# A change to a kernel

A Trainium2 kernel in raw Bass. Each change is traced through the code before it is run; then its result is given, and at the end why.

## The inputs

From the reference program:

~~~python
D_MODEL = 1024
BATCH = 1
SEQ = 512
DEPTH = 2
DEC_BATCH = 8
DEC_SEQ = 8
PAST_LEN = 256
PAGE_SIZE = 128
N_MIXERS = 2
N_A_LAYERS = (DEPTH + 1) // 2
N_B_LAYERS = DEPTH // 2
A_HEADS = 8
A_KDIM = 128
A_VDIM = 256
A_QK_WIDTH = A_HEADS * A_KDIM
A_V_WIDTH = A_HEADS * A_VDIM
A_CHUNK = 32
B_GROUPS = ((128, 1), (512, 4), (2048, 16))
B_HEADS_PER_GROUP = 4
B_HEAD_DIM = 128
B_N_HEADS = len(B_GROUPS) * B_HEADS_PER_GROUP
B_WIDTH = B_N_HEADS * B_HEAD_DIM
B_QBLOCK = 128
ROPE_THETA = 10000.0
EPS = 1e-6
kernel_name = 'hgrn2_dilated_swa_adaln_decode_step'
_drawn_inputs = setup_inputs
def setup_inputs(seed: int = 0) -> dict:
    key = jax.random.key(seed)
    ks = jax.random.split(key, 24)
    nrm = jax.random.normal
    f32 = jnp.float32
    Hg, hd = B_HEADS_PER_GROUP, B_HEAD_DIM
    return {
        'x_prompt': nrm(ks[0], (BATCH, SEQ, D_MODEL), f32),
        'x_sample': nrm(ks[1], (DEC_BATCH, DEC_SEQ, D_MODEL), f32),
        'state_hgrn': 0.5 * nrm(ks[2], (N_A_LAYERS, DEC_BATCH, A_HEADS, A_KDIM, A_VDIM), f32),
        'cache_kv_w128': nrm(ks[3], (N_B_LAYERS, DEC_BATCH, min(128, PAST_LEN), 2, Hg, hd), f32),
        'cache_kv_w512': nrm(ks[4], (N_B_LAYERS, DEC_BATCH, min(512, PAST_LEN), 2, Hg, hd), f32),
        'cache_kv_w2048': nrm(ks[5], (N_B_LAYERS, DEC_BATCH, min(2048, PAST_LEN), 2, Hg, hd), f32),
        'c_prompt': nrm(ks[6], (BATCH, D_MODEL), f32),
        'c_sample': nrm(ks[7], (DEC_BATCH, D_MODEL), f32),
        'norm_w': 1.0 + 0.01 * nrm(ks[8], (DEPTH, D_MODEL), f32),
        'ada_w': 0.5 * D_MODEL ** -0.5 * nrm(ks[9], (DEPTH, D_MODEL, 3 * D_MODEL), f32),
        'ada_b': 0.01 * nrm(ks[10], (DEPTH, 3 * D_MODEL), f32),
        'a_lower_bounds': 0.1 * nrm(ks[11], (DEPTH, A_QK_WIDTH), f32),
        'a_w_in': D_MODEL ** -0.5 * nrm(ks[12], (N_A_LAYERS, D_MODEL, 2 * A_QK_WIDTH + 2 * A_V_WIDTH), f32),
        'a_b_f': 0.1 * nrm(ks[13], (N_A_LAYERS, A_QK_WIDTH), f32),
        'a_g_norm_w': 1.0 + 0.01 * nrm(ks[14], (N_A_LAYERS, A_VDIM), f32),
        'a_w_out': A_V_WIDTH ** -0.5 * nrm(ks[15], (N_A_LAYERS, A_V_WIDTH, D_MODEL), f32),
        'b_w_in': D_MODEL ** -0.5 * nrm(ks[16], (N_B_LAYERS, D_MODEL, 4 * B_WIDTH), f32),
        'b_q_norm_w': 1.0 + 0.01 * nrm(ks[17], (N_B_LAYERS, B_HEAD_DIM), f32),
        'b_k_norm_w': 1.0 + 0.01 * nrm(ks[18], (N_B_LAYERS, B_HEAD_DIM), f32),
        'b_w_out': B_WIDTH ** -0.5 * nrm(ks[19], (N_B_LAYERS, B_WIDTH, D_MODEL), f32),
    }
def setup_inputs(seed=0):
    import zlib
    import numpy as np
    out = dict(_drawn_inputs(seed))
    spreads = {}
    factors = {'cache_kv_w128': 5.913,
     'cache_kv_w512': 8.0,
     'cache_kv_w2048': 8.0,
     'norm_w': 5.781,
     'a_g_norm_w': 8.0,
     'b_q_norm_w': 8.0,
     'b_k_norm_w': 8.0,
     'a_b_f': 3.167}
    for name, (base, spread) in spreads.items():
        noise = np.random.default_rng([zlib.crc32(name.encode()), seed]).standard_normal(out[name].shape)
        drawn = base * np.exp(spread * noise) if base else spread * noise
        out[name] = __import__('jax').numpy.asarray(drawn.astype(out[name].dtype))
    for name, factor in factors.items():
        out[name] = (out[name] * factor).astype(out[name].dtype)
    return out
~~~

## The kernel

This version passes the check below. Parts that the changes do not touch are left out, as marked.

~~~python
from contextlib import ExitStack
import numpy as np
import concourse.bass as bass
from concourse import mybir
F32 = mybir.dt.float32
F32R = mybir.dt.float32r
U8 = mybir.dt.uint8
ALU = mybir.AluOpType
ACT = mybir.ActivationFunctionType
AX_X = mybir.AxisListType.X
P = 128
D = 1024
KD = D // P
TP = 512
DB, DS = 8, 8
TS = DB * DS
T = TP + TS
HT = T // 2
HP = TP // 2
HS = HP + TS
NC_ = DB + 1
PAST = 256
EPS = 1e-6
AH, ADK, ADV = 8, 128, 256
QKW, VW = AH * ADK, AH * ADV
CH = TP // P
LEVELS = (1, 2, 4, 8, 16, 32, 64)
MASKED = 5
BL = 32
NB = CH + 1
XS = 8
BH, BHD = 12, 128
# ... lines 33 to 41 left out
TICKETS = 6
def perm(ap):
    return ap.rearrange("p (i q r) -> p r q i", q=4, r=4)
def quarters(ap):
    return ap.rearrange("p (r q i) -> p r q i", r=4, q=4)
# ... lines 47 to 92 left out
class Count:
    def __init__(self, eng, sem):
        self.eng, self.sem, self.n = eng, sem, 0
    def __call__(self, ins):
        self.n += 1
        ins.then_inc(self.sem, 1)
        self.eng.wait_ge(self.sem, self.n)
def program(nc, I, O):
    with ExitStack() as ctx:
        def sb(name, shape, dt=F32, stack=ctx):
            return stack.enter_context(nc.sbuf_tensor(name, shape, dt))
        def sem(name):
            return ctx.enter_context(nc.semaphore(name))
# ... lines 106 to 108 left out
        h_hi = sb("h_hi", [P, KD, T + TS], F32R)
        h_lo = sb("h_lo", [P, KD, T], F32R)
        h_flat = [h[:].rearrange("p k t -> p (k t)") for h in (h_hi, h_lo)]
        in_place = ExitStack()
        oz_low = sb("oz_low", [P, 2 * AH, T], F32R, stack=in_place)
# ... lines 114 to 116 left out
        ones = sb("ones", [P, P])
        eps = sb("eps", [P, 1])
        ada = sb("ada", [P, 2, 3 * KD, NC_])
# ... lines 120 to 128 left out
        amp = sb("amp", [P, KD, NC_])
        xpark = nc.dram_tensor("xpark", (P, KD * T), F32, kind="Internal").ap()
        PJ = ctx.enter_context(nc.psum_tensor("PJ", [P, 4, 512], F32))
        X = ctx.enter_context(nc.psum_tensor("X", [P, 4, 512], F32))
# ... lines 133 to 140 left out
        raw_split = sem("raw_split")
        raw_used = sem("raw_used")
        hi_done = sem("hi_done")
        pj_ready = sem("pj_ready")
        pj_read = [sem("pj_read0"), sem("pj_read1")]
# ... lines 146 to 149 left out
        n_sq, n_ms, n_r, n_xr, n_lo = (sem(f"n_{x}") for x in "sq ms r xr lo".split())
# ... lines 151 to 176 left out
        ss_ready, ss_mask, ss_max, ss_exp = sem("ss_ready"), sem("ss_mask"), sem("ss_max"), sem("ss_exp")
        cs_in, ws_exp, ps_scaled = sem("cs_in"), sem("ws_exp"), sem("ps_scaled")
        pts_ready, pts_read, os1_ready, os1_read, vc_used = (
            sem(x) for x in "pts_ready pts_read os1_ready os1_read vc_used".split())
# ... lines 181 to 186 stand in the diff
        pre_in, pre_used = [sem(f"pre_in{i}") for i in range(4)], sem("pre_used")
        sq_sum, n_xs, n_hs = sem("sq_sum"), sem("n_xs"), sem("n_hs")
        zeros_done = sem("zeros_done")
        tiles_ready, half_used = sem("tiles_ready"), sem("half_used")
        oh_done, ol_done = sem("oh_done"), sem("ol_done")
        stream = []
        def cols(w, k0, nk, c0, width):
            return w[k0 * P:(k0 + nk) * P, c0:c0 + width].rearrange("(k p) c -> p k c", p=P)
        def piece(key, w, k0, nk, c0, width, freed):
            stream.append((key, cols(w, k0, nk, c0, width), nk, width, freed))
        aw, ow, adaw = I["a_w_in"][0], I["a_w_out"][0], I["ada_w"]
        count = {"split": 0, "used": 0}
        def split_piece(key, w, k0, nk, c0, width, ticket):
            count["split"] += 1
            split_no[key] = (count["split"] - 1, ticket)
            piece(key, w, k0, nk, c0, width, (raw_split, count["split"]))
# ... lines 203 to 205 left out
        split_no = {}
# ... lines 207 to 224 left out
        OUT0 = TICKETS * AH
# ... lines 226 to 268 left out
        def parts_of(key):
            i = split_no[key][0] % SPLITS
            nk, width = stream[index[key]][2:4]
            return [w[:, i, 0:nk * width].rearrange("p (k c) -> p k c", k=nk) for w in (w_hi, w_lo)]
        def split_hi(key):
            act = nc.scalar
            i = split_no[key][0]
            arrived(act, key)
            if i >= SPLITS:
# ... lines 278 to 283 stand in the diff
            size = stream[n][2] * stream[n][3]
            act.activation(w_hi[:, i % SPLITS, 0:size], raw[:, n % RAWS, 0:size], ACT.Copy).then_inc(hi_done, 1)
        def split_lo(key):
            dve = nc.vector
            i, n = split_no[key][0], index[key]
            dve.wait_ge(hi_done, i + 1)
            size = stream[n][2] * stream[n][3]
            dve.tensor_tensor(w_lo[:, i % SPLITS, 0:size], raw[:, n % RAWS, 0:size],
                              w_hi[:, i % SPLITS, 0:size].bitcast(F32), ALU.subtract).then_inc(raw_split, 1)
        def wait_read(eng, t):
            eng.wait_ge(pj_read[t % 2], t // 2 + 1)
        def begin(t):
            if t >= 2:
                wait_read(nc.tensor, t - 2)
            return t % 2
        def pj(t, n=HT):
            return PJ[:, 2 * (t % 2):2 * (t % 2) + 2, 0:n]
        def halves(ap):
            return ap.rearrange("p (e n) -> p e n", e=2)
        def project_T(t, key, ks=range(KD), cut=HT):
            nc.tensor.wait_ge(raw_split, split_no[key][0] + 1)
            s = begin(t) if 0 in ks else t % 2
            wh, wl = parts_of(key)
            for k in ks:
                for i, (a, b) in enumerate(((wh, h_hi), (wh, h_lo), (wl, h_hi))):
                    for e in range(2):
                        n0, n1 = (0, cut) if e == 0 else (cut, T)
                        last = nc.tensor.matmul(PJ[:, 2 * s + e, 0:n1 - n0], a[:, k, :], b[:, k, n0:n1],
                                                start=(k == 0 and i == 0), stop=(k == KD - 1 and i == 2))
            if KD - 1 in ks:
                last.then_inc(pj_ready, 1)
# ... lines 315 to 319 left out
        def project_rows(t, keys, tiles, out_of, between=None):
            begin(t)
            for tile in tiles:
                for k in range(KD):
                    if k % 4 == 0:
                        nc.tensor.wait_ge(raw_split, split_no[keys[k // 4]][0] + 1)
# ... lines 326 to 329 left out
                if tile == tiles[-1]:
                    last.then_inc(pj_ready, 1)
                if between:
                    between(tile)
        def low_half(n, src, dst):
            nc.scalar.activation(dst, src[TS:P], ACT.Copy).then_inc(low_out, 1)
        def add_halves(n, src, low, out):
# ... lines 337 to 340 left out
            nc.vector.tensor_tensor(out, *parts, ALU.add).then_inc(pj_read[1], 1)
# ... lines 342 to 373 left out
        def read_ada(layer, m0, m1, src):
            nc.vector.tensor_tensor(ada[:, layer, m0:m1, :], src,
                                    adab[:, layer, m0:m1].unsqueeze(2).to_broadcast([P, m1 - m0, NC_]),
                                    ALU.add).then_inc(ada_done, 1)
        def read_ada_chunk(chain, c):
            nc.vector.wait_ge(adt_done, c + 1)
            groups = ada_banks[c // 11].rearrange("p (m q n) -> p m n q", q=4, n=32)
            chain(nc.vector.tensor_reduce(out=adsum[:], in_=groups[:, :, 0:NC_, :], axis=AX_X, op=ALU.add))
            read_ada(c // 6, c % 6 * 4, c % 6 * 4 + 4, adsum[:])
        def make_amp(layer, k0, k1):
            nc.vector.scalar_tensor_tensor(out=amp[:, k0:k1], in0=ada[:, layer, KD + k0:KD + k1, :], scalar=1.0,
                                           in1=normw[:, layer, k0:k1].unsqueeze(2).to_broadcast([P, k1 - k0, NC_]),
                                           op0=ALU.add, op1=ALU.mult).then_inc(amp_done, 1)
# ... lines 387 to 449 stand in the diff
            pe = nc.tensor
            if n < 3:
                pe.wait_ge(sq_sum, n + 1)
            else:
                pe.wait_ge(n_sq, n + 4)
            slot = (0, 2, 0, 2, 3)[n]
            for e in range(2):
                last = pe.matmul(X[:, e, 0:HT], ones[:], nsq[:, slot, e * HT:(e + 1) * HT], start=(n == 0), stop=(n == 4))
            last.then_inc(n_ms, 1)
        def first_pe(pe):
            pe.wait_ge(s_x[0], 32)
            for k in range(KD):
# ... lines 462 to 465 left out
                rows, seqs = x_turned(k)
                for t in range(CH):
                    pe.transpose(rows[:, t * P:(t + 1) * P], x_row[:, t, k * P:(k + 1) * P], ident[:])
                pe.transpose(seqs, x_row[0:TS, CH, k * P:(k + 1) * P], ident[0:TS, 0:TS]).then_inc(x_t, 1)
# ... lines 470 to 491 left out
            for k in range(KD):
# ... lines 493 to 495 left out
                if k == 1:
                    pe.wait_ge(n_r, 1)
# ... lines 498 to 500 left out
        def first_tickets(pe, k):
            pe.wait_ge(n_hx, k + 1)
            pe.wait_ge(n_lo, k + 1)
            for t in range(2):
                pe.wait_ge(raw_split, t + 1)
                wh, wl = parts_of(("w", 0, t))
# ... lines 507 to 510 left out
                if k == KD - 1:
                    last.then_inc(pj_ready, 1)
        def first_act(act, chain):
            act.wait_ge(ones_done, 2)
            logs_and_exps()
            for k in range(KD):
# ... lines 517 to 519 left out
                if k >= 4:
                    act.wait_ge(n_ms, (k - 2) // 2)
                act.activation(nsq[:, k % 4, :], xT[:, k, :], ACT.Square).then_inc(n_sq, 1)
            act.wait_ge(n_ms, 5)
            chain(act.activation(halves(rn[:]), X[:, 0:2, 0:HT], ACT.Ln, bias=eps[:, 0:1], scale=1.0 / D))
            act.activation(rn[:], rn[:], ACT.Exp, scale=-0.5).then_inc(n_r, 1)
            act.wait_ge(lb_in, 1)
            act.activation(lb[:], lb[:], ACT.Exp).then_inc(lb_exp, 1)
            split_hi(("w", 0, 1))
            copy = lambda out, src: act.activation(out, src, ACT.Copy)
            for k in range(KD):
                act.wait_ge(n_xr, k + 1)
                act.wait_ge(amp_done, k // 4 + 1)
                chain(act.activation(oz[:, k, 0:TP], oz[:, k, 0:TP], ACT.Identity, scale=amp[:, k, 0:1],
                                     bias=ada[:, 0, k, 0:1]))
# ... lines 535 to 539 left out
        def first_dve(dve, chain):
            def scale_x(k):
                dve.tensor_tensor(oz[:, k, 0:TP], xT[:, k, 0:TP], rn[:, 0:TP], ALU.mult).then_inc(n_xr, 1)
            def low(k):
                dve.wait_ge(n_hx, k + 1)
                dve.tensor_tensor(h_hi[:, k, T:T + TS], oz[:, k, TP:T], h_hi[:, k, TP:T].bitcast(F32), ALU.subtract)
                dve.tensor_tensor(h_lo[:, k, :], oz[:, k, :], h_hi[:, k, 0:T].bitcast(F32), ALU.subtract).then_inc(n_lo, 1)
            def amplitudes(half):
                k0, k1 = 4 * half, 4 * half + 4
# ... lines 549 to 554 left out
                xs = oz[:, k0:k1, TP:T].rearrange("p k (b t) -> p k b t", b=DB)
# ... lines 556 to 558 left out
            for k in range(KD):
                dve.wait_ge(x_t, k + 1)
                rows, seqs = x_turned(k)
# ... lines 562 to 607 left out
        xT = sb("xT0", [P, KD, T], stack=pro)
# ... lines 609 to 650 left out
        xT1 = sb("xT1", [P, KD, T], stack=st1)
        nsq1 = sb("nsq1", [P, 2, T], stack=st1)
        rn1 = sb("rn1", [P, T], stack=st1)
        rnp = sb("rnp", [P, T], stack=st1)
        yg = sb("yg", [P, 2, TS], stack=st1)
# ... lines 656 to 659 left out
        def pool_scan(pool, h):
# ... lines 661 to 663 left out
            seqs = lambda ap: ap[:, TP:T].rearrange("p (n t) -> p n t", t=DS)
# ... lines 665 to 793 left out
        def dve_sub(dve, h, i):
# ... lines 795 to 804 left out
            else:
                for ap, o, n in ((b_[:, 0:TP], d[:, 0:TP], P), (b_[:, TP:T], d[:, TP:T], DS)):
                    bb, oo = (y.rearrange("p (c t) -> p c t", t=n) for y in (ap, o))
                    ins = dve.tensor_tensor(oo, bb[:, :, n - 1:n].to_broadcast([P, bb.shape[1], n]), bb, ALU.subtract)
                ins.then_inc(sub_done, 1)
        def dve_step(dve, chain, h):
# ... lines 811 to 888 left out
            if scan:
# ... lines 890 to 893 left out
                for c in range(1, CH):
                    ins = dve.scalar_tensor_tensor(out=sc[:, c], in0=sc[:, c - 1], scalar=dl[:, gb, c:c + 1],
# ... lines 896 to 906 left out
            def new_states(b0, ready, bank, read):
                dve.wait_ge(ready, g + 1)
                for i in range(4):
                    n = b0 + i % 2 + i // 2 * 4
                    ins = dve.scalar_tensor_tensor(out=s0[:, gb, n], in0=s0[:, gb, n],
# ... lines 912 to 922 left out
        def dve_residual(dve, chain, layer, t, m, xT, yg):
            s = t % 2
            dve.wait_ge(pj_ready, t + 1)
            gate = ada[:, layer, 2 * KD + m, 0:1]
            y, ys, x = PJ[:, 2 * s:2 * s + 2, 0:HP], PJ[:, 2 * s + 1, HP:HS], xT[:, m, 0:TP]
            pairs = [(y, halves(x))]
            if layer:
                y = y.rearrange("p e (r q i) -> p e r q i", r=2, q=4)
                pairs = [(y[:, r // 2, r % 2], perm(x)[:, r]) for r in range(4)]
            for y, x in pairs:
                dve.scalar_tensor_tensor(out=x, in0=y, scalar=gate, in1=x, op0=ALU.mult, op1=ALU.add)
            seqs = lambda ap: ap.rearrange("p (b t) -> p b t", b=DB)
            chain(dve.tensor_tensor(seqs(yg[:, s]), seqs(ys),
                                    ada[:, layer, 2 * KD + m, 1:].unsqueeze(2).to_broadcast([P, DB, DS]), ALU.mult))
            dve.tensor_tensor(xT[:, m, TP:T], xT[:, m, TP:T], yg[:, s], ALU.add).then_inc(pj_read[s], 1)
# ... lines 938 to 1084 left out
        def pe_out(pe, name, m, blocks):
            layer, nk = (0, 8) if name == "out0" else (1, 6)
            t = (OUT0, OUT1)[layer] + m
            for n in blocks:
                if n % nk == 0:
                    pe.wait_ge(raw_split, split_no[(name, m, n // nk)][0] + 1)
                if n == 0:
                    begin(t)
                if m == 0:
                    pe.wait_ge(ol_done, 2 * AH * layer + n + 1)
                wh, wl = parts_of((name, m, n // nk))
                blk = n if layer == 0 else n % 3 * GH + n // 3
                lo = oz_low[:, blk, :]
                for i, (a, b) in enumerate(((wh, o_hi(n)), (wh, lo), (wl, o_hi(n)))):
                    for e, (x, z) in enumerate(((0, HP), (HP, T))):
                        last = pe.matmul(PJ[:, 2 * (t % 2) + e, 0:z - x], a[:, n % nk, :], b[:, x:z],
# ... lines 1101 to 1106 stand in the diff
            act = nc.scalar
            act.wait_ge(pj_ready, OUT0)
            for n in range(n0, n1):
                act.wait_ge(fin_done, n + 1)
                act.activation(o_hi(n), oz[:, n, :], ACT.Copy).then_inc(oh_done, 1)
        def oz_lo(n0, n1):
            for n in range(n0, n1):
                nc.vector.wait_ge(oh_done, n + 1)
                nc.vector.tensor_tensor(oz_low[:, n, :], oz[:, n, :], o_hi(n).bitcast(F32),
                                        ALU.subtract).then_inc(ol_done, 1)
# ... lines 1117 to 1122 left out
            pe_out(nc.tensor, "out0", 0, range(out0_done[0], upto))
# ... lines 1124 to 1172 left out
        xa = kvc[:].rearrange("p s b c -> p (s b c)")[:, 0:KD * T].rearrange("p (k t) -> p k t", k=KD)
# ... lines 1174 to 1179 left out
        n0, n12 = 2 * P, 2 * P
        masks = ((m0, masks_raw[:, 0:n0], I["c_mask0"]),
                 (m12[:].rearrange("p g k -> p (g k)"), masks_raw[:, n0:n0 + n12], I["c_mask12"]),
                 (ms_, masks_raw[0:TS, n0 + n12:n0 + n12 + MS], I["c_masks"]))
# ... lines 1184 to 1189 left out
        SCALE = BHD ** -0.5
# ... lines 1191 to 1193 left out
        GROUP_OF = (0, 1, 1, 2)
        kv_total, kv_count = [], [0] * KVS
        def kv_tile(j, i):
            return (8 * j + i) % KVS
# ... lines 1198 to 1205 stand in the diff
            slot = m % KVS
            src = I[CACHES[n]][0, :, :, side, j, :].rearrange("b k c -> k b c")
            if n == 3:
                parts = [(kvc[16 * x:16 * x + 16, slot], src[x:PAST:16]) for x in range(DS)]
            else:
                k0 = P * (n == 2)
                parts = [(kvc[:, slot], src[k0:k0 + P])]
            for dst, ap in parts:
                sp.dma_start(dst, ap).then_inc(kv_in[slot], 16)
        def kv_value(j, i):
            m = 8 * j + i
            return 16 * sum(DS if x % 4 == 3 else 1 for x in range(m % KVS, m + 1, KVS))
# ... lines 1218 to 1230 left out
        def store_v(sp, j):
            sp.wait_ge(v0_done, j + 1)
            sp.wait_ge(pj_read[1], (ticket_a(j, 7)) // 2 + 1)
# ... lines 1234 to 1237 left out
        after = {}
# ... lines 1239 to 1265 left out
        def rope_act(act, chain, j, g, c):
            t0, n, p, bank = chunk(c)
            u = 9 * j + 3 * g + c
            if c == 0:
                act.wait_ge(tiles_ready, 4 * j + g + 1)
            else:
                act.wait_ge(pj_ready, ticket_a(j, 2 * g + c // 2) + 1)
# ... lines 1273 to 1281 left out
            for x in range(2 * n):
                ins = act.activation(sq_[0:p, x * BHD:(x + 1) * BHD],
# ... lines 1284 to 1286 left out
            chain(act.activation(rr[0:p, u % 2, 0:2 * n], ssum[0:p, u % 2, 0:2 * n], ACT.Ln, bias=eps[0:p, 0:1],
                                 scale=1.0 / BHD))
            act.activation(rr[0:p, u % 2, 0:2 * n], rr[0:p, u % 2, 0:2 * n], ACT.Exp, scale=-0.5).then_inc(a_rr, 1)
        def rope_dve(dve, chain, j, g, c):
# ... lines 1291 to 1299 left out
            dve.tensor_tensor(xn, chunk_in(j, g, c), rr[0:p, u % 2, 0:2 * n].rearrange("p (t s) -> p t s", t=n)
                              .unsqueeze(3).to_broadcast([p, n, 2, BHD]), ALU.mult).then_inc(done, 1)
# ... lines 1302 to 1313 left out
        def rope_pool(pool, j, g, c):
# ... lines 1315 to 1328 left out
            nc.gpsimd.tensor_tensor(out, out, ra[0:p, 0:n * 256], ALU.add).then_inc(rows_done, 1)
        def rows_k(pe, j, t, tile, kk, first):
            key = ("a", j, t + kk)
            pe.wait_ge(raw_split, split_no[key][0] + 1)
            for k in range(4):
                passes = row_passes(tile, 4 * kk + k, *parts_of(key))
                for i, (a, b) in enumerate(passes):
                    last = pe.matmul(PJ[:, tile // 2, tile % 2 * 256:tile % 2 * 256 + 256], a, b[:, k, :],
# ... lines 1337 to 1339 left out
        def pe_rows_01(pe, j, t):
# ... lines 1341 to 1344 left out
            for tile in range(2):
                for kk in range(2):
                    last = rows_k(pe, j, t, tile, kk, kk == 0)
# ... lines 1348 to 1354 stand in the diff
                for i, (a, b) in enumerate(passes):
# ... lines 1356 to 1373 stand in the diff
                    last.then_inc(half_used, 1)
            last.then_inc(pj_ready, 1)
        def pe_rows_23s(pe, j, t):
            begin(ticket_a(j, t))
            begin(ticket_a(j, t + 1))
# ... lines 1379 to 1383 left out
            for tile in (3, 4):
                rows_k(pe, j, t, tile, 1, False).then_inc(pj_ready, 1)
# ... lines 1386 to 1536 left out
        def pe_attention(pe, j):
            a, old = j - 1, j > 0
            for k in range(12 if j < GH - 1 else 8):
# ... lines 1540 to 1542 left out
                    if k == 0:
                        pe_first_rows(pe)
                elif k < 8 and k % 2 == 0:
                    pe_rows_01(pe, j, k)
# ... lines 1547 to 1552 stand in the diff
                        pe_st(pe, a, 3)
                        pe_swap(pe, 2 * a + 1, 0)
                    if k == 2:
                        pe_pt0(pe, a)
# ... lines 1557 to 1564 left out
                if old and k == 7:
# ... lines 1566 to 1620 left out
        def act_attention(act, chain, j):
            a, old = j - 1, j > 0
            def qkt(g):
# ... lines 1624 to 1632 left out
                act.activation(qkT[:, g, :, TP:T], X[:, 2, 0:2 * TS].rearrange("p (s t) -> p s t", s=2),
                               ACT.Copy).then_inc(qkt_read, 1)
# ... lines 1635 to 1650 left out
            def exps(g):
                act.wait_ge(s_max, 3 * j + g + 1)
                for r in range(CH):
                    if g == 0:
                        x, low, total = p0[:, r, 0 if r else P:], nat[:, 0, r:r + 1], nat[:, 1, r:r + 1]
                    else:
                        x, low, total = p12[:, g - 1, r, :], nm[:, g, r:r + 1], sm[:, g, r:r + 1]
                    ins = act.activation(x, x, ACT.Exp, scale=SCALE, bias=low, accum_out=total)
# ... lines 1659 to 1697 left out
            for k in range(12 if j < GH - 1 else 8):
# ... lines 1699 to 1702 left out
                elif 7 <= k <= 8:
                    if k == 7:
# ... lines 1705 to 1709 left out
                        for g in range(2):
                            ins = act.activation(vr[:, 1 + g, 0:CH, :], PJ[:, 0:2, :].rearrange(
# ... lines 1712 to 1784 left out
        def dve_attention(dve, chain, j):
            a, old = j - 1, j > 0
            def mask(g):
# ... lines 1788 to 1791 left out
                if g == 0:
                    for t0, t1, c0 in ((0, 1, P), (1, CH, 0)):
                        ins = dve.scalar_tensor_tensor(
# ... lines 1795 to 1797 left out
                else:
                    x = p12[:, g - 1]
                    parts = ((nm[:, g], x),)
                    ins = dve.scalar_tensor_tensor(
# ... lines 1802 to 1805 left out
                for low, x in parts:
                    ins = dve.tensor_reduce(out=low, in_=x, axis=AX_X, op=ALU.max, negate=True)
                chain(ins)
                low = nm[:, g] if g else nat[:, 0]
# ... lines 1810 to 1869 left out
            def scale_p0(a):
# ... lines 1871 to 1877 left out
                for t0, t1, c0 in ((0, 1, P), (1, CH, 0)):
                    x = p0[:, t0:t1, c0:]
                    ins = dve.tensor_tensor(x, x, cx0[:, t0:t1].unsqueeze(2).to_broadcast([P, t1 - t0, 2 * P - c0]), ALU.mult)
# ... lines 1881 to 1884 left out
            def seq_scale(a):
# ... lines 1886 to 1888 left out
                for g in range(3):
                    x = ps_[0:TS, SEG[g]:SEG[g + 1]]
                    ins = dve.tensor_scalar(x, x, cxs[0:TS, g:g + 1], None, ALU.mult)
# ... lines 1892 to 2018 left out
        def _(sp):
            x_tiles = I["x_prompt"][0].rearrange("(t p) f -> p t f", p=P)
            sp.dma_start(ident[:], I["c_ident"]).then_inc(s_ident, 16)
            sp.dma_start(x_row[:, 0:CH, 0:D // 2], x_tiles[:, :, 0:D // 2]).then_inc(s_x[0], 16)
            sp.dma_start(x_row[0:TS, CH, :], I["x_sample"].rearrange("b t f -> (b t) f")).then_inc(s_x[0], 16)
            sp.dma_start(x_row[:, 0:CH, D // 2:D], x_tiles[:, :, D // 2:D]).then_inc(s_x[1], 16)
# ... lines 2025 to 2029 left out
            for n, (key, src, nk, width, freed) in enumerate(stream):
# ... lines 2031 to 2046 left out
                if key == ("w", 0, 2):
                    sp.wait_ge(x_sb, KD)
                    sp.dma_start(xpark, xT[:].rearrange("p k t -> p (k t)")).then_inc(parked, 16)
# ... lines 2050 to 2055 left out
                if key == ("out0", 1, 1):
# ... lines 2057 to 2060 left out
                    sp.dma_start(xT1[:].rearrange("p k t -> p (k t)"), xpark).then_inc(unparked, 16)
# ... lines 2062 to 2068 left out
                if key == ("a", 0, 2):
                    wait_read(sp, OUT0 + 6)
                    wait_read(sp, OUT0 + 7)
                    sp.dma_start(xpark1, xT1[:].rearrange("p k t -> p (k t)")).then_inc(parked1, 16)
# ... lines 2073 to 2083 left out
        def _(pool):
            nc.gpsimd.memset(ones[:], 1.0).then_inc(ones_done, 1)
            nc.gpsimd.memset(eps[:], EPS).then_inc(ones_done, 1)
            nc.gpsimd.memset(scT[:], 0.0).then_inc(ones_done, 1)
            for n in range(3):
                s = n % 2 * 2
                pool.wait_ge(n_sq, 2 * n + 2)
                nc.gpsimd.tensor_tensor(nsq[:, s], nsq[:, s], nsq[:, s + 1], ALU.add).then_inc(sq_sum, 1)
            pool.wait_ge(n_ms, 5)
# ... lines 2093 to 2095 left out
            nc.gpsimd.tensor_tensor(twice[:], ident[:, 0:TS], ident[:, TS:P], ALU.add).then_inc(ones_done, 1)
            for h in range(AH + 1):
                if h < AH:
                    pool_scan(pool, h)
# ... lines 2100 to 2107 stand in the diff
            pool.wait_ge(zeros_done, 1)
            pool.wait_ge(tab_done, 1)
            for j in range(GH):
                for g in range(3):
                    for c in range(3):
                        rope_pool(pool, j, g, c)
                for g in range(3):
# ... lines 2115 to 2117 left out
                    nc.gpsimd.tensor_copy(qs[:, :, 0:DS], qkT[:, g, 0, TP:T].rearrange("p (b t) -> p b t", b=DB)).then_inc(qs_done, 1)
        @block.scalar
        def _(act):
# ... lines 2121 to 2131 left out
            split_hi(("w", 0, 2))
            for h in range(AH + 2):
                act_step(act, chain, h)
            logs_and_exps()
            for m in range(KD):
# ... lines 2137 to 2144 stand in the diff
                act_attention(act, chain, j)
            for m in range(KD):
                split_out(split_hi, "out1", m)
                if m:
# ... lines 2149 to 2153 left out
        def _(dve):
# ... lines 2155 to 2169 left out
            make_amp(1, 0, KD)
            dve.wait_ge(amp_done, 3)
            dve.wait_ge(unparked, 16)
            for m in range(KD):
# ... lines 2174 to 2184 stand in the diff
            for j in range(GH):
                dve_attention(dve, chain, j)
            dve.wait_ge(unparked1, 16)
            for m in range(KD):
                split_out(split_lo, "out1", m)
                dve_residual(dve, chain, 1, OUT1 + m, m, xT2, yg2)
        @block.tensor
        def _(pe):
            pe.wait_ge(ones_done, 1)
            for _ in range(WARM):
                pe.matmul(X[:, 0, 0:P], ones[:], ones[:], start=True, stop=True)
# ... lines 2196 to 2200 left out
            for _ in range(6):
                pe.matmul(X[:, 0, 0:P], ones[:], ones[:], start=True, stop=True)
            first_pe(pe)
            for h in range(AH + 2):
# ... lines 2205 to 2214 stand in the diff
            for m in range(KD):
                pe_out(pe, "out1", m, range(BH))
                if m:
                    pe_y(pe, m - 1)
# ... lines 2219 to 2222 left out
OUTPUTS = (("y_prompt", (1, TP, D)), ("y_sample", (DB, DS, D)),
           ("hgrn_prompt", (1, 1, AH, ADK, ADV)), ("hgrn_sample", (1, DB, AH, ADK, ADV)),
           ("kv128_prompt", (1, 1, 128, 2, GH, BHD)), ("kv128_sample", (1, DB, DS, 2, GH, BHD)),
           ("kv512_prompt", (1, 1, TP, 2, GH, BHD)), ("kv512_sample", (1, DB, DS, 2, GH, BHD)),
           ("kv2048_prompt", (1, 1, TP, 2, GH, BHD)), ("kv2048_sample", (1, DB, DS, 2, GH, BHD)))
# ... lines 2228 to 2231 left out
    arrays, I, O = {}, {}, {}
# ... lines 2233 to 2236 left out
        I[name] = nc.dram_tensor(f"in_{name}_dram", a.shape, mybir.dt.from_np(a.dtype), kind="ExternalInput").ap()
# ... lines 2238 to 2242 left out
~~~

## The check

Each version is built for the chip and then run in the instruction-level simulator with its race detector on. The run must end, and the outputs must be finite and agree with the reference within bounds. A version can fail by a data race, a semaphore race, a deadlock, NaN or inf, wrong values, a read of memory that it has not written, or a refusal by the build. The simulator fills memory that was never written with NaN and refuses most reads of bytes that still belong to an earlier tile. The race detector takes semaphore waits and drains, with what follows from them, as order. Queue order serves between TensorE's matmuls and transposes, except in the row-tile case below; on another engine it does not order a compute instruction's write after an earlier compute instruction's read, whatever the distance. It also counts as data races, when nothing orders them, two engines on one PSUM bank and 32-partition quadrant, reads included; two matmuls from different row tiles of one tiling mode into one bank and quadrant; and two Pool instructions in which different Q7 cores both read or both write the same 16 partitions, the cores being counted from each operand's start partition. A wait on an engine's compute instruction covers its earlier compute instructions. Most reads of SBUF or PSUM bytes last written under another tensor's name are refused, padding included.

## Change 1, to the kernel above

~~~diff
--- before.py
+++ after.py
@@ -181,6 +181,7 @@
         parked1, unparked1, y_t, y_read = (sem(x) for x in "parked1 unparked1 y_t y_read".split())
         y_out = [sem("y_out0"), sem("y_out1")]
         n_hx = sem("n_hx")
+        out_half, x_half = sem("out_half"), sem("x_half")
         par_in, par_t, par_done = sem("par_in"), sem("par_t"), sem("par_done")
         swap_in, swap_out, swap_read = sem("swap_in"), sem("swap_out"), sem("swap_read")
         low_out, seq_xn = sem("low_out"), sem("seq_xn")
@@ -278,6 +279,8 @@
                 old = split_keys[i - SPLITS]
                 if old[0] == "a" and old[2] in (0, 2, 4, 6):
                     act.wait_ge(half_used, 4 * old[1] + old[2] // 2 + 1)
+                elif old == ("out0", KD - 1, 0):
+                    act.wait_ge(out_half, 2)
                 else:
                     act.wait_ge(pj_ready, split_no[old][1] + 1)
             n = index[key]
@@ -387,63 +390,139 @@
         def norm_pe(sq, k):
             pe = nc.tensor
             pe.wait_ge(n_sq, KD + k + 1)
-            for e in range(2):
-                last = pe.matmul(X[:, e, 0:HT], ones[:], sq[:, k % 2, e * HT:(e + 1) * HT],
-                                 start=(k == 0), stop=(k == KD - 1))
+            for e, (n0, n1) in enumerate(((0, HP), (HP, T))):
+                last = pe.matmul(X[:, e, 0:n1 - n0], ones[:], sq[:, k % 2, n0:n1], start=(k == 0), stop=False)
             last.then_inc(n_ms, 1)
+        def norm_pe_last(sq, e):
+            pe = nc.tensor
+            pe.wait_ge(n_sq, 2 * KD + e)
+            n0, n1 = ((0, HP), (HP, T))[e]
+            pe.matmul(X[:, e, 0:n1 - n0], ones[:], sq[:, (KD - 1) % 2, n0:n1], start=False, stop=True).then_inc(n_ms, 1)
         def logs_and_exps():
             nc.scalar.preload_act_table_set("natural_log_exp_and_others")
         def norm_square(xT, sq, k):
             act = nc.scalar
             if k >= 2:
                 act.wait_ge(n_ms, 5 + k - 1)
-            act.activation(sq[:, k % 2, :], xT[:, k, :], ACT.Square).then_inc(n_sq, 1)
+            act.activation(quarters(sq[:, k % 2, 0:TP]), perm(xT[:, k, 0:TP]), ACT.Square)
+            act.activation(sq[:, k % 2, TP:T], xT[:, k, TP:T], ACT.Square).then_inc(n_sq, 1)
+        def last_square(e):
+            act, k = nc.scalar, KD - 1
+            if e == 0:
+                act.wait_ge(n_ms, 5 + k - 1)
+                act.wait_ge(x_half, 1)
+            else:
+                wait_read(act, OUT0 + k)
+                act.activation(nsq1[:, k % 2, TP:T], xT1[:, k, TP:T], ACT.Square)
+            act.activation(quarters(nsq1[:, k % 2, 0:TP])[:, 2 * e:2 * e + 2], perm(xT1[:, k, 0:TP])[:, 2 * e:2 * e + 2],
+                           ACT.Square).then_inc(n_sq, 1)
         def second_norm_act(act, chain):
-            act.wait_ge(n_ms, 5 + KD)
-            chain(act.activation(halves(rn1[:]), X[:, 0:2, 0:HT], ACT.Ln, bias=eps[:, 0:1], scale=1.0 / D))
-            act.activation(quarters(rnp[:, 0:TP]), perm(rn1[:, 0:TP]), ACT.Exp, scale=-0.5)
-            act.activation(rnp[:, TP:T], rn1[:, TP:T], ACT.Exp, scale=-0.5).then_inc(n_r, 1)
-            for k in range(KD):
-                act.wait_ge(n_xr, KD + k + 1)
-                act.activation(h_hi[:, k, 0:TP], xa[:, k, 0:TP], ACT.Identity, bias=ada[:, 1, k, 0:1]).then_inc(n_hx, 1)
-                if k == 1:
-                    split_hi(("a", 0, 1))
-            act.wait_ge(n_hs, 3)
-            act.activation(h_hi[:, :, TP:T], xa[:, :, TP:T], ACT.Copy).then_inc(n_hx, 1)
+            def inverse_root(e):
+                n0, n1 = ((0, HP), (HP, T))[e]
+                act.wait_ge(n_ms, 5 + KD + e)
+                chain(act.activation(rn1[:, n0:n1], X[:, e, 0:n1 - n0], ACT.Ln, bias=eps[:, 0:1], scale=1.0 / D))
+                act.activation(rnp[:, n0:n1], rn1[:, n0:n1], ACT.Exp, scale=-0.5).then_inc(n_r, 1)
+            def hi(e, k0, k1):
+                c = slice(HP * e, HP * e + HP)
+                for k in range(k0, k1):
+                    act.wait_ge(n_xr, KD * (1 + e) + k + 1)
+                    act.activation(h_hi[:, k, c], xa[:, k, c], ACT.Identity, bias=ada[:, 1, k, 0:1]).then_inc(n_hx, 1)
+            last_square(0)
+            inverse_root(0)
+            act.wait_ge(out_half, 2)
+            hi(0, 0, 2)
+            split_hi(("a", 0, 1))
+            hi(0, 2, 5)
+            last_square(1)
+            hi(0, 5, KD)
+            inverse_root(1)
+            hi(1, 0, 5)
+            act.wait_ge(n_hs, 4)
+            act.activation(h_hi[:, :, TP:T], xa[:, :, TP:T], ACT.Copy).then_inc(n_hs, 1)
+            hi(1, 5, KD)
             split_hi(("a", 0, 2))
         def amplify(m):
             dve = nc.vector
-            seqs = lambda ap: ap.rearrange("p (b t) -> p b t", b=DB)
             wait_read(dve, OUT0 + m)
             dve.tensor_scalar(quarters(xa[:, m, 0:TP]), perm(xT1[:, m, 0:TP]), amp[:, m, 0:1], None, ALU.mult)
-            dve.tensor_tensor(seqs(xa[:, m, TP:T]), seqs(xT1[:, m, TP:T]),
-                              amp[:, m, 1:].unsqueeze(2).to_broadcast([P, DB, DS]), ALU.mult).then_inc(n_xs, 1)
-        def second_norm_dve(dve):
-            def scale_x(k):
-                dve.tensor_tensor(xa[:, k, :], xa[:, k, :], rnp[:], ALU.mult).then_inc(n_xr, 1)
-            def low(k):
-                dve.wait_ge(n_hx, KD + k + 1)
-                dve.scalar_tensor_tensor(out=h_lo[:, k, 0:TP], in0=xa[:, k, 0:TP], scalar=ada[:, 1, k, 0:1],
-                                         in1=h_hi[:, k, 0:TP].bitcast(F32), op0=ALU.add, op1=ALU.subtract).then_inc(n_lo, 1)
+            amplify_seqs(m)
+        def amplify_seqs(m):
+            seqs = lambda ap: ap.rearrange("p (b t) -> p b t", b=DB)
+            nc.vector.tensor_tensor(seqs(xa[:, m, TP:T]), seqs(xT1[:, m, TP:T]),
+                                    amp[:, m, 1:].unsqueeze(2).to_broadcast([P, DB, DS]), ALU.mult).then_inc(n_xs, 1)
+        def amplify_half(e):
+            dve, m, r = nc.vector, KD - 1, slice(2 * e, 2 * e + 2)
+            if e == 0:
+                dve.wait_ge(x_half, 1)
+            else:
+                wait_read(dve, OUT0 + m)
+            ins = dve.tensor_scalar(quarters(xa[:, m, 0:TP])[:, r], perm(xT1[:, m, 0:TP])[:, r], amp[:, m, 0:1], None, ALU.mult)
+            if e == 0:
+                ins.then_inc(n_xs, 1)
+            else:
+                amplify_seqs(m)
+        def residual_half(chain, e):
+            dve, m = nc.vector, KD - 1
+            s = m % 2
+            if e == 0:
+                dve.wait_ge(out_half, 1)
+            else:
+                dve.wait_ge(pj_ready, OUT0 + m + 1)
+            fours = lambda ap: ap.rearrange("p (a r) -> p a r", r=4)[:, :, 2 * e:2 * e + 2]
+            y = PJ[:, 2 * s + e, 0:HT].rearrange("p (a r) -> p a r", r=2)
+            x = fours(xT1[:, m, 0:TP])
+            dve.scalar_tensor_tensor(out=x, in0=y[:, 0:P], scalar=ada[:, 0, 2 * KD + m, 0:1], in1=x,
+                                     op0=ALU.mult, op1=ALU.add).then_inc(x_half, 1)
+            by_seq = lambda ap: ap.rearrange("p (b a) r -> p b a r", b=DB)
+            chain(dve.tensor_tensor(by_seq(fours(yg[:, s])), by_seq(y[:, P:]),
+                                    ada[:, 0, 2 * KD + m, 1:].unsqueeze(2).unsqueeze(3).to_broadcast([P, DB, 2, 2]), ALU.mult))
+            if e:
+                dve.tensor_tensor(xT1[:, m, TP:T], xT1[:, m, TP:T], yg[:, s], ALU.add).then_inc(pj_read[s], 1)
+        def second_norm_dve(dve, chain):
+            def scale_x(e, k):
+                c = slice(HP * e, HP * e + HP)
+                dve.tensor_tensor(xa[:, k, c], xa[:, k, c], rnp[:, c], ALU.mult).then_inc(n_xr, 1)
+            def low(e, k):
+                c = slice(HP * e, HP * e + HP)
+                dve.wait_ge(n_hx, KD * (1 + e) + k + 1)
+                if e == 0 and k < KD - 1:
+                    dve.wait_ge(out_half, 3 + k)
+                dve.scalar_tensor_tensor(out=h_lo[:, k, c], in0=xa[:, k, c], scalar=ada[:, 1, k, 0:1],
+                                         in1=h_hi[:, k, c].bitcast(F32), op0=ALU.add, op1=ALU.subtract).then_inc(n_lo, 1)
+            residual_half(chain, 0)
+            amplify_half(0)
             dve.wait_ge(n_xs, KD)
             dve.wait_ge(n_r, 2)
-            scale_x(0)
+            scale_x(0, 0)
             for k in range(1, KD):
-                scale_x(k)
-                dve.wait_ge(n_xr, KD + k)
-                low(k - 1)
+                scale_x(0, k)
+                low(0, k - 1)
                 if k == 2:
                     split_lo(("a", 0, 1))
-            dve.wait_ge(n_xr, 2 * KD)
-            xs = xa[:, :, TP:T].rearrange("p k (b t) -> p k b t", b=DB)
-            dve.tensor_tensor(xs, xs, ada[:, 1, 0:KD, 1:].unsqueeze(3).to_broadcast([P, KD, DB, DS]),
-                              ALU.add).then_inc(n_hs, 1)
-            low(KD - 1)
-            dve.wait_ge(n_hx, 2 * KD + 1)
-            for low_seqs in (h_lo[:, :, TP:T], h_hi[:, :, T:T + TS]):
-                ins = dve.tensor_tensor(low_seqs, xa[:, :, TP:T], h_hi[:, :, TP:T].bitcast(F32), ALU.subtract)
-            ins.then_inc(n_lo, 1)
+                if k == 4:
+                    residual_half(chain, 1)
+                    amplify_half(1)
+            dve.wait_ge(n_xs, KD + 1)
+            dve.wait_ge(n_r, 3)
+            scale_x(1, 0)
+            low(0, KD - 1)
+            for k in range(1, KD):
+                scale_x(1, k)
+                low(1, k - 1)
+            low(1, KD - 1)
             split_lo(("a", 0, 2))
+        def second_norm_seqs(pool):
+            xs = xa[:, :, TP:T]
+            pool.wait_ge(n_xs, KD + 1)
+            pool.wait_ge(n_r, 3)
+            nc.gpsimd.tensor_tensor(xs, xs, rnp[:, TP:T].unsqueeze(1).to_broadcast([P, KD, TS]), ALU.mult).then_inc(n_hs, 1)
+            pool.wait_ge(n_hs, 3)
+            by_seq = xs.rearrange("p k (b t) -> p k b t", b=DB)
+            nc.gpsimd.tensor_tensor(by_seq, by_seq, ada[:, 1, 0:KD, 1:].unsqueeze(3).to_broadcast([P, KD, DB, DS]),
+                                    ALU.add).then_inc(n_hs, 1)
+            pool.wait_ge(n_hs, 5)
+            for low_seqs in (h_hi[:, :, T:T + TS], h_lo[:, :, TP:T]):
+                nc.gpsimd.tensor_tensor(low_seqs, xs, h_hi[:, :, TP:T].bitcast(F32), ALU.subtract).then_inc(n_hs, 1)
         def x_turned(k):
             return PJ[:, 2 * (k % 2), :], PJ[:, 2 * (k % 2) + 1, 0:TS]
         def first_norm_pe(n):
@@ -1101,6 +1180,25 @@
                                          start=(n == 0 and i == 0), stop=(n == 2 * nk - 1 and i == 2))
             if blocks and blocks[-1] == 2 * nk - 1:
                 last.then_inc(pj_ready, 1)
+        def pe_out_halves(pe):
+            m = KD - 1
+            t = begin(OUT0 + m)
+            for e in range(2):
+                for n in range(16):
+                    if n % 8 == 0:
+                        pe.wait_ge(raw_split, split_no[("out0", m, n // 8)][0] + 1)
+                    wh, wl = parts_of(("out0", m, n // 8))
+                    for i, (a, b) in enumerate(((wh, o_hi(n)), (wh, oz_low[:, n, :]), (wl, o_hi(n)))):
+                        last = pe.matmul(PJ[:, 2 * t + e, 0:HT].rearrange("p (a r) -> p a r", r=2), a[:, n % 8, :],
+                                         b.rearrange("p (a r) -> p a r", r=4)[:, :, 2 * e:2 * e + 2],
+                                         start=(n == 0 and i == 0), stop=(n == 15 and i == 2))
+                    if n == 15 if e == 0 else 7 <= n < 15:
+                        last.then_inc(out_half, 1)
+                    if e == 1 and n == 4:
+                        norm_pe_last(nsq1, 0)
+                if e == 0:
+                    norm_pe(nsq1, m - 1)
+            last.then_inc(pj_ready, 1)
         def o_hi(n):
             return h_flat[n // 8][:, n % 8 * T:(n % 8 + 1) * T]
         def oz_hi(n0, n1):
@@ -1198,8 +1296,9 @@
         def kv_load(sp, j, i):
             m, n, side = 8 * j + i, i % 4, i // 4
             if m == 0:
-                sp.wait_ge(n_hx, 2 * KD + 1)
-                sp.wait_ge(n_lo, 2 * KD + 1)
+                sp.wait_ge(n_hx, 3 * KD)
+                sp.wait_ge(n_lo, 3 * KD)
+                sp.wait_ge(n_hs, 7)
             if m >= KVS:
                 jj, ii = divmod(m - KVS, 8)
                 sp.wait_ge(*((kc_t, 4 * jj + ii + 1) if ii < 4 else (vc_used, jj + 1)))
@@ -1348,7 +1447,6 @@
             last.then_inc(tiles_ready, 1)
         def pe_first_rows(pe):
             wait_read(pe, OUT0 + KD - 2)
-            wait_read(pe, OUT0 + KD - 1)
             parts = [parts_of(("a", 0, kk)) for kk in range(2)]
             def product(out, tile, k):
                 passes = row_passes(tile, k, *parts[k // 4])
@@ -1356,18 +1454,20 @@
                     last = pe.matmul(out, a, b[:, k % 4, :], start=(k == 0 and i == 0),
                                      stop=(k == KD - 1 and i == len(passes) - 1))
                 return last
-            for k in range(KD):
-                if k % 4 == 0:
-                    pe.wait_ge(raw_split, split_no[("a", 0, k // 4)][0] + 1)
-                pe.wait_ge(n_hx, KD + k + 1)
-                pe.wait_ge(n_lo, KD + k + 1)
-                for tile in range(CH):
-                    last = product(PJ[:, tile, 0:256], tile, k)
-                    if k == KD - 1 and tile == 1:
-                        last.then_inc(tiles_ready, 1)
-            last.then_inc(pj_ready, 1)
-            pe.wait_ge(n_hx, 2 * KD + 1)
-            pe.wait_ge(n_lo, 2 * KD + 1)
+            for e in range(2):
+                for k in range(KD):
+                    if e == 0 and k % 4 == 0:
+                        pe.wait_ge(raw_split, split_no[("a", 0, k // 4)][0] + 1)
+                    if e == 1 and k == 0:
+                        wait_read(pe, OUT0 + KD - 1)
+                    pe.wait_ge(n_hx, KD * (1 + e) + k + 1)
+                    pe.wait_ge(n_lo, KD * (1 + e) + k + 1)
+                    for tile in (2 * e, 2 * e + 1):
+                        last = product(PJ[:, tile, 0:256], tile, k)
+                    if e == 0 and k == 4:
+                        norm_pe_last(nsq1, 1)
+                last.then_inc((tiles_ready, pj_ready)[e], 1)
+            pe.wait_ge(n_hs, 6)
             for k in range(KD):
                 last = product(X[:, 2, 0:256], CH, k)
                 if k == 3:
@@ -1547,6 +1647,8 @@
                 elif k < 8:
                     pe_rows_23s(pe, j, k - 1)
                 else:
+                    if j == 0 and k == 8:
+                        pe.wait_ge(n_hs, 7)
                     project_T(ticket_a(j, k), ("a", j, k), cut=HP if k == 8 else HT)
                 if old:
                     if k == 0:
@@ -2100,8 +2202,10 @@
                 if 1 <= h <= AH - 2:
                     pool.wait_ge(sq_done, h)
                     nc.gpsimd.tensor_tensor(sq0[:, 0], sq0[:, 0], sq0[:, 1], ALU.add).then_inc(sum_done, 1)
-            pool.wait_ge(n_lo, 2 * KD + 1)
-            pool.wait_ge(n_hx, 2 * KD + 1)
+            second_norm_seqs(pool)
+            pool.wait_ge(n_lo, 3 * KD)
+            pool.wait_ge(n_hx, 3 * KD)
+            pool.wait_ge(n_hs, 7)
             pool.wait_ge(parked1, 16)
             nc.gpsimd.memset(qs, 0.0).then_inc(zeros_done, 1)
             nc.gpsimd.memset(pz[:], 0.0).then_inc(zeros_done, 1)
@@ -2137,8 +2241,9 @@
                 split_out(split_hi, "out0", m)
                 if m == KD - 1:
                     split_hi(("a", 0, 0))
-                wait_read(act, OUT0 + m)
-                norm_square(xT1, nsq1, m)
+                if m < KD - 1:
+                    wait_read(act, OUT0 + m)
+                    norm_square(xT1, nsq1, m)
             second_norm_act(act, chain)
             act.wait_ge(parked1, 16)
             for j in range(GH):
@@ -2174,11 +2279,12 @@
                 split_out(split_lo, "out0", m)
                 if m == KD - 1:
                     split_lo(("a", 0, 0))
-                dve_residual(dve, chain, 0, OUT0 + m, m, xT1, yg)
-                amplify(m)
+                if m < KD - 1:
+                    dve_residual(dve, chain, 0, OUT0 + m, m, xT1, yg)
+                    amplify(m)
                 if m == 3:
                     attention_tables(dve, chain)
-            second_norm_dve(dve)
+            second_norm_dve(dve, chain)
             attention_masks(dve)
             dve.wait_ge(tab_done, 1)
             dve.wait_ge(parked1, 16)
@@ -2205,10 +2311,10 @@
                 pe_step(pe, h)
             out0_units(16)
             pe.wait_ge(ada_done, 4 + AH)
-            for m in range(1, KD):
+            for m in range(1, KD - 1):
                 pe_out(pe, "out0", m, range(16))
                 norm_pe(nsq1, m - 1)
-            norm_pe(nsq1, KD - 1)
+            pe_out_halves(pe)
             for j in range(GH):
                 pe_attention(pe, j)
             pe_last(pe)
~~~

### Trace

1. Hunks in order.
 - Semaphores `out_half` and `x_half` are added.
 - `split_hi` releases the slot of ("out0",7,0) on `out_half` 2.
 - The second norm is rewritten in halves: X banks 0 and 1 at widths 256 and 320, nsq1 in permuted order, sequence columns moved to Pool under `n_hs`.
 - `pe_out_halves` replaces `pe_out` for m=7, in PJ banks 2 and 3.
 - `kv_load`, `pe_first_rows`, `project_T` and the Pool, ACT, DVE and PE main loops get new counts.

2. Counts before the second norm. Old waits `KD + k + 1` put `n_hx`, `n_lo`, `n_xr` and `n_sq` at 8; `n_ms` is 5, `n_r` is 1, `n_xs` is 0. The old `wait_ge(n_hs, 3)` after one increment puts `n_hs` at 2.

3. Norm counts. `norm_square` for k=0..6 gives n_sq 9..15; `last_square` gives 16 and 17. `norm_pe` k=6 waits 15. `norm_pe_last` waits `2 * KD + e`, 16 and 17. `n_ms` goes 6..12, then 13 and 14; `inverse_root(e)` waits 13 and 14. The last squares reuse nsq1 slot 1, last read by norm k=5 at n_ms 11, which is `5 + k - 1` for k=7. All agree.

4. Is the column order consistent? nsq1 is written through `quarters`, with r outermost, so columns 0:256 hold tokens with t%4 in {0,1}. `fours` takes `2e:2e+2` of the same residue. rnp needs no further permutation, and xa is in the same order. Tiles 2e and 2e+1 cover columns 256e..256e+255. X[:,1] takes columns 256:576, 320 wide, within a bank.

5. Shapes of the half output. 288 = 144 × 2; b is 576 = 144 × 4 cut to two residues. `y[:, 0:P]` is 128 × 2, the prompt. `y[:, P:]` is 16 × 2, split to 8 × 2 × 2, matching the broadcast gate. Each half accumulates in its own PSUM bank with one start and one stop.

6. Do DVE and PE meet in a bank? DVE reads bank 2 after `out_half` 1, when PE writes bank 3 and X bank 0. Bank 3 is read after pj_ready 56. `pe_first_rows` e=0 writes banks 0 and 1 after OUT0+6 is read; e=1 writes 2 and 3 only after `wait_read(pe, OUT0 + KD - 1)`. ACT's Ln on X bank 0 may run while PE finishes PJ; `norm_pe_last(nsq1, 1)` writes bank 1. No pair meets.

7. May h_hi and h_lo be overwritten while the second half reads o_hi? o_hi(0..7) lies in h_hi's first 4608 columns, o_hi(8+k) exactly in h_lo block k. `out_half` becomes 2 at e=1, n=7, and 2+j at n=7+j. ACT waits 2 before `hi(0, 0, 2)`, so all of h_hi is free. `low(0, k)` waits 3+k, meaning n=8+k is done. k=7 has no such wait, but that call follows `residual_half(chain, 1)`, which waits pj_ready 56. Matmuls complete in program order by the Trainium skill on TensorE. Closed.

8. The weight slot of ("out0",7,0): its last read is n=7 of e=1, and `out_half` 2 is that matmul. ("out0",7,1) still waits pj_ready. SPLITS is in lines left out. If `a00` were the key reusing ("out0",7,0), ACT would block before `last_square(0)`, which PE needs at n=4. The placement of `split_hi(("a", 0, 1))` after the `out_half` wait suggests otherwise, but no printed line settles it.

9. Deadlock walk. PE: e=0 gives out_half 1, norm k=6, then n=4 waits n_sq 16. DVE `residual_half(0)` needs out_half 1 only and sets x_half; ACT squares to 16, and PE goes on. ACT Ln at 13, then out_half 2, hi 0 and 1, `split_hi(a01)`, hi 2..4. DVE at k=4 has done scale 0..4 and low 0..3, with n_hx up to 12, then `residual_half(1)`. That raises pj_read[1] to 28, so `last_square(1)` passes.
   PE in first rows at k=4 needs n_lo 13, from DVE's k=5, which follows; then n_sq 17 is met and n_ms reaches 14. hi 5..7 need n_xr 14..16, which DVE issues before it waits n_r 3. ACT e=1: hi 0..4, then n_hs 4 from Pool, which needs n_xs 9 and n_r 3. No cycle.

10. Removed `dve.wait_ge(n_xr, KD + k)` before `low`: does DVE read its own unfinished xa? `low(e, k)` waits n_hx 8(1+e)+k+1, raised by ACT after waiting n_xr at the same number. The order follows through ACT. `scale_x(0, .)` needs n_xs 8: seven amplifies plus `amplify_half(0)`. `scale_x(1, .)` needs 9.

11. yg slot 1 was last read at m=5 by the instruction raising pj_read; DVE waited on that in `amplify(5)`. Both half products are chained before the add. xT1 half 1 is rewritten after pj_ready 56, which follows n_sq 16, so ACT's first square is over.

12. Sequence columns: n_hs goes Pool 3, Pool 4, ACT 5, Pool 6, Pool 7, each waited by the next engine that depends on it. The last two Pool operations are mutually independent. Operands are SBUF from partition 0, so each Q7 core stays on its partitions. PE takes 6 for rows of tile CH; whether those passes read h_lo is in left-out `row_passes`, though the h_hi columns T:T+TS exist for stacking. `project_T`, which reads h_lo, waits 7 at j=0, k=8.

13. Reuse of rnp and xa while Pool reads them. Pool reads rnp in its first operation; ACT waits n_hs 4, and DVE's `low(1, 5)` and later wait n_hx raised after that point. kvc is refilled only after n_hx 24, n_lo 24 and n_hs 7. The final Pool memsets wait all three and parked1. `attention_masks` is left out, but DVE reaches it after those orders; Pool's xa reads beyond n_hs 4 lie in kvc.

14. Weighing. The riskiest new access is `low(0, k)` writing h_lo while PE still multiplies from it; `dve.wait_ge(out_half, 3 + k)` closes it, and pj_ready closes k=7. Remaining doubt sits in SPLITS, `row_passes` and placement of unseen tensors. The printed counts all agree, so the forecast is a pass.

Verdict before the run: it passes the check (chance of passing: 77 in 100).

### Result

The version passed the check. It also gave the right result on a Trainium2 chip.

## Why change 1 passed

A near version failed with a data race:

~~~text
RaceCondition: Single-core race (core 0)
WRITE(h_lo) without proper synchronization with prior op READ(h_lo) which is PE instruction #4975, but this WRITE is only synchronized with PE instructions through #4963.
Prior Instruction I-10900 :  PE Matmult out=[dt.float32@PJ_set+1536:[[2048, 128], [1, 288]]] in=[dt.float32r@h_lo_set+2:[[4608, 128], [4, 144], [1, 2]], dt.float32r@w_lo_set:[[3072, 128], [1, 128]]] start_tensor_calc=False stop_tensor_calc=False tile_size=(128, 128) tile_position=(0, 0) 
[cut]
~~~

From that version to this one:

~~~diff
--- before.py
+++ after.py
@@ -430,4 +430,5 @@
             last_square(0)
             inverse_root(0)
+            act.wait_ge(out_half, 2)
             hi(0, 0, 2)
             split_hi(("a", 0, 1))
@@ -485,4 +486,6 @@
                 c = slice(HP * e, HP * e + HP)
                 dve.wait_ge(n_hx, KD * (1 + e) + k + 1)
+                if e == 0 and k < KD - 1:
+                    dve.wait_ge(out_half, 3 + k)
                 dve.scalar_tensor_tensor(out=h_lo[:, k, c], in0=xa[:, k, c], scalar=ada[:, 1, k, 0:1],
                                          in1=h_hi[:, k, c].bitcast(F32), op0=ALU.add, op1=ALU.subtract).then_inc(n_lo, 1)
@@ -1190,5 +1193,5 @@
                                          b.rearrange("p (a r) -> p a r", r=4)[:, :, 2 * e:2 * e + 2],
                                          start=(n == 0 and i == 0), stop=(n == 15 and i == 2))
-                    if e == 0 and n == 15 or e == 1 and n == 7:
+                    if n == 15 if e == 0 else 7 <= n < 15:
                         last.then_inc(out_half, 1)
                     if e == 1 and n == 4:
~~~

The easiest place to break is `low(0, k)`. It writes `h_lo[:, k, 0:256]`, and `o_hi(8 + k)` is exactly `h_lo` block k, which PE still multiplies from in the e=1 half of `pe_out_halves`.

The near version's message names that pair from the PE side. The output `PJ_set+1536` is bank 3, so e=1. The input `h_lo_set+2` is residue 2 of block 0, so n=8, and `w_lo` makes it the third pass.

The known order ends at #4963. #4975 is twelve after #4963, which fits nine matmuls for n=5..7 and three for n=8, if waits are not counted. So #4963 is likely `norm_pe_last(nsq1, 0)` after n=4, whose `n_ms` reaches DVE through `n_r`. The write is not named; `low(0, 0)` is likely.

In the near version `out_half` rose in e=1 only at n=7, so no value told DVE that n=8 was done. Now `7 <= n < 15` raises it after each of these products, and `dve.wait_ge(out_half, 3 + k)` holds `low(0, k)` until n=8+k is complete. From k=4 on, `residual_half(chain, 1)` has also waited for pj_ready 56, which covers k=7 too.

The rule is the check's: unordered accesses to the same bytes, at least one of them a write, are a race. The Trainium skill supplies matmul completion in program order.

The trace in hindsight. Step 7 decided it: its `out_half` counts, 2 at n=7 and 2+j at n=7+j, recount correctly, and it named the lines whose absence made the near version race.

Step 6 says PE then "writes bank 3 and X bank 0"; `norm_pe(nsq1, m - 1)` writes X banks 0 and 1. DVE touches neither, so the finding stands.

Step 13 says of `attention_masks` that "DVE reaches it after those orders"; the printed DVE lines reach only n_hs 5, through n_hx 24, which covers ACT's copy issued before `hi(1, 5, KD)`, not n_hs 7.

Steps 8, 12 and 13 rested on left-out lines: SPLITS, `row_passes`, `attention_masks`. The pass settles step 8's deadlock doubt. The message's row of 3072, at 8 × 128 per slot, makes SPLITS likely 3, so `("a", 0, 1)` reuses the slot.

To carry over. When a consumer is split so that the next stage starts inside it, and that stage overwrites a buffer viewed under another layout, map each written block to the last read of it and check that a semaphore value exists for that read and is waited for.
